# A change to a kernel

A Trainium2 kernel in raw Bass. Each change is traced through the code before it is run; then its result is given, and at the end why.

## The inputs

From the reference program:

~~~python
D_MODEL = 1024
BATCH = 1
SEQ = 1024
DEPTH = 2
DEC_BATCH = 8
DEC_SEQ = 8
PAST_LEN = 1024
PAGE_SIZE = 128
N_EVEN = (DEPTH + 1) // 2
N_ODD = DEPTH // 2
PLE_DIM = 256
D_FF = 4 * D_MODEL
HG_WIDTH = D_MODEL // 2
HG_HEADS = 4
HG_DK = HG_WIDTH // HG_HEADS
HG_DV = HG_DK
HG_CHUNK = 64
DA_WIDTH = D_MODEL - HG_WIDTH
DA_HEADS = 4
DA_DV = DA_WIDTH // DA_HEADS
DA_DH = DA_DV // 2
DA_QK = DA_HEADS * 2 * DA_DH
Q_BLOCK = 128
IN_SPLITS = [HG_WIDTH, 2 * HG_WIDTH, 3 * HG_WIDTH, 4 * HG_WIDTH,
             4 * HG_WIDTH + DA_QK, 4 * HG_WIDTH + 2 * DA_QK]
IN_COLS = 4 * HG_WIDTH + 2 * DA_QK + DA_WIDTH
RW_HEAD = 64
RW_HEADS = D_MODEL // RW_HEAD
RW_DECAY_LORA = 64
RW_A_LORA = 64
RW_V_LORA = 32
RW_GATE_LORA = 160
ALPHA = (2.0 * DEPTH) ** 0.25
BETA = (8.0 * DEPTH) ** -0.25
LN_EPS = 1e-5
RMS_EPS = 1e-6
GN_EPS = 64e-5
F_MIN = 1e-30
NEG_BIG = -1e30
kernel_name = 'hybrid_hgrn2_diffattn_rwkv7_step'
~~~

The reference program's inputs, by name, type and shape:

~~~text
x_prompt: float32 [1, 1024, 1024]
x_sample: float32 [8, 8, 1024]
cache_k: float32 [1, 80, 128, 4, 2, 64]
cache_v: float32 [1, 80, 128, 4, 128]
state_hgrn: float32 [1, 8, 4, 128, 128]
state_wkv: float32 [1, 8, 16, 64, 64]
state_shift: float32 [1, 8, 1024]
page_table: int32 [8, 8]
p_prompt: float32 [2, 1, 1024, 256]
p_sample: float32 [2, 8, 8, 256]
w_in_even: float32 [1, 1024, 3584]
w_out_even: float32 [1, 1024, 1024]
hg_lb_logits: float32 [1, 512]
hg_norm_g: float32 [1, 128]
da_lam_q1: float32 [1, 64]
da_lam_k1: float32 [1, 64]
da_lam_q2: float32 [1, 64]
da_lam_k2: float32 [1, 64]
da_norm_g: float32 [1, 128]
rw_mix: float32 [1, 6, 1024]
rw_w_r: float32 [1, 1024, 1024]
rw_w_k: float32 [1, 1024, 1024]
rw_w_v: float32 [1, 1024, 1024]
rw_w_o: float32 [1, 1024, 1024]
rw_w0: float32 [1, 1024]
rw_w1: float32 [1, 1024, 64]
rw_w2: float32 [1, 64, 1024]
rw_a0: float32 [1, 1024]
rw_a1: float32 [1, 1024, 64]
rw_a2: float32 [1, 64, 1024]
rw_v0: float32 [0, 1024]
rw_v1: float32 [0, 1024, 32]
rw_v2: float32 [0, 32, 1024]
rw_g1: float32 [1, 1024, 160]
rw_g2: float32 [1, 160, 1024]
rw_k_k: float32 [1, 1024]
rw_k_a: float32 [1, 1024]
rw_r_k: float32 [1, 16, 64]
rw_lnx_g: float32 [1, 1024]
rw_lnx_b: float32 [1, 1024]
ln1_g: float32 [2, 1024]
ln1_b: float32 [2, 1024]
ln2_g: float32 [2, 1024]
ln2_b: float32 [2, 1024]
mlp_up: float32 [2, 1024, 4096]
mlp_down: float32 [2, 4096, 1024]
ple_proj: float32 [2, 256, 1024]
ple_gate: float32 [2, 1024, 1024]
~~~

## The kernel

This version passes the check below. Parts that the changes do not touch are left out, as marked.

~~~python
import math
from contextlib import ExitStack
import concourse.bass as bass
from concourse import mybir
F32 = mybir.dt.float32
F32R = mybir.dt.float32r
BF16 = mybir.dt.bfloat16
I32 = mybir.dt.int32
ALU = mybir.AluOpType
ACT = mybir.ActivationFunctionType
AX = mybir.AxisListType
P = 128
D = 1024
KT = D // P
TP = 1024
NSEQ, LSEQ = 8, 8
TS = NSEQ * LSEQ
T = TP + TS
BLKS = TP // P
HEADS = 4
# ... lines 21 to 26 left out
SPANS = [(0, 512), (512, 512), (1024, TS)]
CUTS = [(0, 364), (364, 364), (728, 360)]
SLOTS = 6
BANK = 512
NEG = -1e30
LEVELS = 7
KV_SLOTS = 5
CH = 64
# ... lines 35 to 41 stand in the diff
    "mlp1": (4, 16, 16), "ple1": (4, 4, 4),
}
def before(stage, count):
    total = 0
    for name, sizes in STAGES.items():
        if name == stage:
            return total
        total += count(name, *sizes)
# ... lines 50 to 52 left out
def unit(stage, i, u):
    _, _, per = STAGES[stage]
    slots = SLOTS if stage == "in" else 2
    slot = u % slots
    base = before(stage, lambda s, t, j, n: t * in_slot(s, slot, n))
    return slot, i * in_slot(stage, slot, per) + (base + u // slots)
def job(stage, i, j):
# ... lines 60 to 66 stand in the diff
    base = before(stage, lambda s, t, n, u: 0 if s in ("in", "lora") else t * n)
    return i * per + (base + j)
# ... lines 69 to 85 left out
def trunk_program(nc, a, o):
    with ExitStack() as ctx:
        def sb(name, cols, dt=F32, rows=P):
# ... lines 89 to 91 left out
        xa = sb("xa", KT * T)
# ... lines 93 to 97 left out
        ring = sb("ring", SLOTS * 1024)
        ident = sb("ident", P)
        ones = sb("ones", P)
# ... lines 101 to 114 left out
        ps = ctx.enter_context(nc.psum_tensor("ps", [P, 8 * BANK], F32))
        EPS_LN, EPS_RMS, EPS_GN, TEN_LN2, NLAM, LAMC = (cst[:, n:n + 1] for n in range(6))
        def xs(t, k, lo=0, n=T):
            return t[:, k * T + lo:k * T + lo + n]
        def blocks(t, width=P):
            return t[:, 0:BLKS * width].rearrange("p (n c) -> p n c", c=width)
        def carve(start, sizes, of=None):
            of = big if of is None else of
            got, at = {}, start
            for name, cols in sizes:
                got[name] = of[:, at:at + cols]
                at += cols
            return got
        e = carve(KT * T, [("QH", T), ("GH", T), ("HG", T), ("T1", T),
                           ("FH", T), ("QB", T), ("EB", T), ("ML", LEVELS * T),
# ... lines 130 to 136 stand in the diff
        xin = big[:, 0:9 * D]
        prow = e["SC"][:, 0:256]
        lamv = e["GM"][:, 0:256]
        pl = carve(8 * T, [("ROWS", 9 * PLE)])
# ... lines 141 to 172 left out
        w_land = [sem(f"w_land{s}") for s in range(SLOTS)]
        w_used = [sem(f"w_used{s}") for s in range(SLOTS)]
        job_done = sem("job_done")
        job_free = [sem(f"job_free{q}") for q in range(2)]
        (in_rows, in_x, in_misc, consts, par_tr, par_ok, xt_done, xt_copied, lam_ok,
# ... lines 178 to 181 left out
         srinv, attn_done, kv_used) = (sem(n) for n in (
# ... lines 183 to 210 left out
        def pset(q, lo=0, n=T, r0=0, r1=P):
            return ps[r0:r1, q * 3 * BANK + lo:q * 3 * BANK + lo + n]
# ... lines 213 to 217 left out
        def bank(b, n=BANK, lo=0, r0=0, r1=P):
            return ps[r0:r1, b * BANK + lo:b * BANK + lo + n]
        def group_pair(name, pair):
            g0, g1 = pair
# ... lines 222 to 228 stand in the diff
            eng.wait_ge(hg_stored, 32 * i + 32)
            eng.sem_inc(passed, 1)
# ... lines 231 to 243 left out
        def _(sp):
# ... lines 245 to 248 left out
            for half, rows in ((0, rows0), (1, rows1)):
                at = 0
                for src, n in rows:
                    flat = src.flatten().rearrange("(r c) -> r c", c=P)
                    sp.dma_start(prow[at:at + n, half * P:(half + 1) * P], flat).then_inc(in_rows, 16)
# ... lines 254 to 259 left out
            sp.dma_start(xin[0:TS, BLKS * D:9 * D], a["x_sample"].rearrange("b t c -> (b t) c")).then_inc(in_x, 16)
            def load_unit(stage, i, u, src, kt=KT, width=P):
                slot, used = unit(stage, i, u)
                sp.wait_ge(w_used[slot], used + 1)
                dst = ring[:, slot * 1024:slot * 1024 + kt * width].rearrange("p (k c) -> p k c", c=width)
# ... lines 265 to 271 stand in the diff
                    sp.wait_ge(attn_done, i)
                sp.dma_start(e["S0"].rearrange("p (b v) -> p b v", v=P),
                             a["state_hgrn"][0][:, bass.ds(i, 1)].rearrange("b a k v -> k (a b) v")
                             ).then_inc(s0_land, 16)
            def load_kv(i):
                load_pages(sp, i, 0, kv_land)
            sp.wait_ge(in_misc, 5 * 16)
            load_in(0, range(7))
            load_s0(0)
            with sp.Fori(0, HEADS - 1) as i:
                load_in(i + 1, range(SLOTS))
                load_kv(i)
                load_s0(i + 1)
                load_in(i + 1, range(SLOTS, 7))
            load_kv(HEADS - 1)
            def load_square(stage, src):
                with sp.Fori(0, STAGES[stage][0]) as i:
                    for j in range(4):
                        load_unit(stage, i, j, src[:, bass.ds(i * 512 + j * P, P)])
            def load_mlp(layer):
# ... lines 292 to 302 left out
                with sp.Fori(0, 4) as i:
                    for j in range(2):
                        cols = bass.ds(i * 256 + j * P, P)
# ... lines 306 to 350 left out
            for b in range(9):
                n = P if b < BLKS else TS
                dst = o["y_prompt"][0][b * P:(b + 1) * P, :] if b < BLKS else \
                    o["y_sample"].rearrange("b t c -> (b t) c")
                sp.wait_ge(y_rows, b + 1)
                sp.dma_start(dst, yout[0:n, b * D:(b + 1) * D]).then_inc(y_stored, 16)
            sp.wait_ge(y_stored, 9 * 16)
            sp.wait_ge(shift_stored, 2 * 16)
            sp.wait_ge(kv_stored, HEADS * 4 * 16)
            sp.wait_ge(hg_stored, HEADS * 2 * 16)
            sp.wait_ge(wkv_stored, KT * 2 * 16)
        @block.gpsimd
        def _(pool):
# ... lines 364 to 415 left out
            with pool.Fori(0, HEADS) as i:
# ... lines 417 to 423 left out
                for name, t in (("k", e["KO"]), ("v", e["DV"])):
# ... lines 425 to 427 left out
                    pool.dma_start(ds_[:, bass.ds(i * P, P)], t[0:TS, 1024:1152]).then_inc(kv_stored, 16)
# ... lines 429 to 511 left out
        def _(act):
            def f(out, in_, func, **kw):
                return act.activation(out, in_, func, **kw)
            for q in range(2):
                act.drain().then_inc(job_free[q], 1)
# ... lines 517 to 522 left out
            for k in range(KT):
                act.wait_ge(xt_done, k + 1)
                f(xs(xa, k), pset(k % 2), ACT.Copy).then_inc(xt_copied, 1)
            def rsqrt_mean(dst, src, n, eps):
                f(dst, src, ACT.Ln, scale=1.0 / n, bias=eps)
                act.drain()
                return f(dst, dst, ACT.Exp, scale=-0.5)
            def by_block(dst, q):
                f(dst[:, 0:1024], pset(q, 0, 1024), ACT.Copy)
                return f(dst[0:TS, 1024:1152], pset(q, 1024, P, 0, TS), ACT.Copy)
            act.wait_ge(lam_ok, 1)
# ... lines 534 to 559 stand in the diff
                f(e["T1"], e["T1"], ACT.Exp).then_inc(hg_exp, 1)
                for lv in range(LEVELS):
                    act.wait_ge(hg_pre, i * 10 + 4 + lv)
# ... lines 563 to 587 stand in the diff
                    n = (qb + 1) * P
                    act.wait_ge(nmax_ok, i * 8 + qb + 1)
                    if qb:
                        act.wait_ge(wtr_done, i * 12 + (qb if qb < 5 else 2 * qb - 4))
                    f(e["P0"][:, 0:n], bank(3, n), ACT.Exp, scale=0.125, bias=small[:, 26:27],
                      accum_out=small[:, 28:29])
# ... lines 594 to 599 stand in the diff
                        if g == 0 and qb:
# ... lines 601 to 606 stand in the diff
                        act.wait_ge(sqk_done, i * 16 + 2 * b - 1)
                    f(e["KTS"][:, 0:512], bank(6), ACT.Copy).then_inc(kta_ok, 1)
                act.wait_ge(s_nmax, i + 1)
                f(e["P0"], pset(1), ACT.Exp, scale=0.125, bias=small[:, 31:32], accum_out=small[:, 32:33])
                act.drain().then_inc(s_probs, 1)
                act.wait_ge(swt_done, i + 1)
# ... lines 613 to 623 stand in the diff
                    f(ln[f"SQ{k}"], xs(src, k), ACT.Square).then_inc(ln_sq, 1)
                split_w(stage, 0, 0)
                if n % 2:
                    split_w(stage, 0, 1, 256)
                    act.wait_ge(pt_tr, n)
                    f(xs(pt_hi, 0), pset(0), ACT.Copy).then_inc(xhi_ok, 1)
                act.wait_ge(ln_var, n + 1)
                rsqrt_mean(ln["RSTD"], pset(1), D, EPS_LN).then_inc(ln_rstd, 1)
                for k in range(KT):
                    act.wait_ge(ln_y, 8 * n + k + 1)
                    f(xs(x_hi if n % 2 == 0 else h_hi, k), xs(xa, k), ACT.Identity,
                      bias=par[:, b + k:b + k + 1]).then_inc(xhi_ok, 1)
                for k in range(KT):
                    act.wait_ge(xlo_ok, split_base(f"norm{n}") + k + 1)
                    f(xs(xa, k), xs(xa, k), ACT.Identity, bias=par[:, b + k:b + k + 1]).then_inc(ln_done, 1)
            def split_w(stage, i, j, cols=1024):
                slot, used = unit(stage, i, j)
                act.wait_ge(w_land[slot], used * 16 + 16)
                act.wait_ge(job_done, job(stage, i, j)[2] - 1)
                f(w_hi[j % 2][:, 0:cols], ring[:, slot * 1024:slot * 1024 + cols], ACT.Copy).then_inc(whi_ok, 1)
            def square(stage, hi, src):
                split_w(stage, 0, 0)
                for k in range(KT):
                    f(xs(hi, k), xs(src, k), ACT.Copy).then_inc(xhi_ok, 1)
                for t in range(1, KT):
                    split_w(stage, t // 4, t % 4)
            def mlp(layer):
                stage = f"mlp{layer}"
                def trip(i, final):
                    for j in range(1, 2 * KT + 1):
# ... lines 654 to 657 left out
                        if j <= KT:
                            t = j - 1
                            q, used, n = job(stage, i, t)
                            act.wait_ge(job_done, n + 1)
# ... lines 662 to 664 left out
                            last.then_inc(job_free[q], 1)
                            act.drain().then_inc(relu_ok, 1)
                            act.wait_ge(hid_ok, i * 8 + (32 * layer + t + 1))
                            f(xs(h_hi, t), hidden, ACT.Copy).then_inc(hhi_ok, 1)
# ... lines 669 to 673 left out
                for t in range(KT):
                    if t + 1 < KT:
                        split_w(stage, (t + 1) // 2, (t + 1) % 2 * 2)
                    q, used, n = job(stage, t // 2, t % 2 * 2)
                    act.wait_ge(job_done, n + 1)
# ... lines 679 to 681 left out
                    last.then_inc(job_free[q], 1)
# ... lines 683 to 685 left out
            act.wait_ge(attn_done, HEADS)
# ... lines 687 to 696 left out
            for j, (dst, src, func) in enumerate((
                    (hid_wa[0:64, :], (0, 64), ACT.Tanh), (hid_wa[64:P, :], (64, P), ACT.Copy),
                    (hid_g1, (0, P), ACT.Sigmoid), (hid_g2[0:32, :], (0, 32), ACT.Sigmoid))):
                q, used, n = job("lora", 0, j)
                act.wait_ge(job_done, n + 1)
                for from_, lo, n in pieces(q, *src):
                    last = f(like(dst[:, lo:lo + n], lo), from_, func)
                last.then_inc(job_free[q], 1)
            act.drain().then_inc(lora_ok, 1)
            act.wait_ge(shift_stored, 32)
            def evacuate(m, name, i, j):
                q, used, n = job(name, i, j)
                act.wait_ge(job_done, n + 1)
# ... lines 710 to 712 left out
                last.then_inc(job_free[q], 1)
# ... lines 714 to 716 left out
            for m, name in enumerate("rkv"):
                split_w(name, 0, 0)
                for k in range(KT):
                    act.wait_ge(xm_ok, 3 + m * KT + k + 1)
                    f(xs(r_hi, k), xs(mixed[1], k), ACT.Copy).then_inc(xhi_ok, 1)
# ... lines 722 to 791 left out
            def inverse(i, n=None):
                act.wait_ge(ws_tr, i + 1)
                f(w["ST0"], bank(5), ACT.Copy).then_inc(ws_ok, 1)
                for lv in range(1, RWL):
                    if lv < 3:
                        act.wait_ge(x_done, i * 10 + x_at(lv, -1))
                        f(w["X"][:, 1024:1088], bank(4, CH, CH), ACT.Copy)
                        f(w["XT"][:, 1024:1088], bank(4, CH, 2 * CH), ACT.Copy).then_inc(x_ok, 1)
# ... lines 800 to 808 left out
            def states(i, n=None):
                act.wait_ge(tu_done, i * 3 + 1)
                f(gs_tu, bank(4, P).rearrange("p (m c) -> p m c", m=2), ACT.Copy).then_inc(tu_ok, 1)
                act.wait_ge(tu_done, i * 3 + 2)
                f(g_tu[0], bank(2, 1024).rearrange("p (n m c) -> p n m c", m=2, c=CH), ACT.Copy).then_inc(tu_ok, 1)
                if n is not None:
                    exponents(n)
                for c in range(NCH):
# ... lines 817 to 820 left out
                    f(w["S"][:, (c + 1) * CH:(c + 2) * CH], bank(c % 2, CH, c // 2 * CH), ACT.Identity,
                      scale=small[:, 40 + c:41 + c]).then_inc(st_ok, 1)
# ... lines 823 to 826 left out
                f(w["YS"][:, TP:T], bank(7, TS), ACT.Copy).then_inc(ev_ok, 1)
# ... lines 828 to 830 left out
                f(w["SO"][:, 512:576], bank(6, CH), ACT.Copy).then_inc(ev_ok, 1)
                f(w["SO"][:, 0:512], bank(4), ACT.Copy).then_inc(ev_ok, 1)
# ... lines 833 to 862 left out
        def _(v):
            def tt(out, x, y, op):
                return v.tensor_tensor(out, x, y, op)
# ... lines 866 to 892 left out
            v.drain()
            seqs = lambda t: t[:, TP:T].rearrange("p (b s) -> p b s", s=LSEQ)
# ... lines 895 to 905 stand in the diff
                v.tensor_scalar(e["EB"], e["FH"], 1e-30, 2.0 ** 50, ALU.max, ALU.mult)
                v.drain()
# ... lines 908 to 914 stand in the diff
                v.drain().then_inc(hg_pre, 1)
                b8 = blocks(e["GH"])
                tt(blocks(e["T1"]), b8[:, :, P - 1:P].broadcast_to([P, BLKS, P]), b8, ALU.subtract)
                tt(seqs(e["T1"]), seqs(e["GH"])[:, :, 7:8].broadcast_to([P, NSEQ, LSEQ]), seqs(e["GH"]), ALU.subtract)
# ... lines 919 to 923 left out
                for lv in range(LEVELS):
                    lo, up, m, n = halves(e["GH"], lv)
                    mlo, mup, _, _ = halves(e["ML"][:, lv * T:(lv + 1) * T], lv)
                    mid = lo[:, :, m - 1:m].broadcast_to([P, n, m])
# ... lines 928 to 939 stand in the diff
                v.drain().then_inc(hg_ready, 1)
                for blk in range(9):
                    r, nl, t = (P, 8, P) if blk < BLKS else (TS, 4, TS)
                    v.wait_ge(gram_done, i * 9 + blk + 1)
# ... lines 944 to 964 left out
                for b in range(NSEQ):
                    at = TP + b * LSEQ + LSEQ - 1
# ... lines 967 to 970 left out
                v.wait_ge(rinv_ok, i + 1)
                tt(e["QH"], pset(0), e["T1"], ALU.mult)
                v.drain()
                v.scalar_tensor_tensor(out=lo8[:, bass.ds(i * T, T)], in0=e["QH"], scalar=par[:, 248:249],
                                       in1=e["HG"], op0=ALU.mult, op1=ALU.mult)
                v.drain().then_inc(hg_done, 1)
# ... lines 977 to 982 left out
                    v.tensor_copy(qp[rows, :, 64 * c:64 * c + 8], seqs(e["DQ"])[rows])
                    v.tensor_copy(qa[rows, 64 * c:64 * c + 64], e["DQ"][rows, TP:T])
                v.drain().then_inc(qp_ok, 1)
                for qb in range(BLKS):
                    n = (qb + 1) * P
                    v.wait_ge(qk_done, i * 8 + qb + 1)
# ... lines 989 to 997 left out
                    v.wait_ge(probs_ok, i * 8 + qb + 1)
# ... lines 999 to 1002 left out
                    v.tensor_scalar(e["P1"][:, 0:n], e["P1"][:, 0:n], small[:, 35:36], None, ALU.mult)
                    v.drain()
                    v.scalar_tensor_tensor(out=e["P1"][:, 0:n], in0=e["P0"][:, 0:n], scalar=small[:, 34:35],
                                           in1=e["P1"][:, 0:n], op0=ALU.mult, op1=ALU.add)
# ... lines 1007 to 1026 left out
                v.wait_ge(srinv, i + 1)
                tt(e["P1"], pset(0), e["P0"], ALU.mult)
                v.drain()
                v.tensor_scalar(lo8[:, bass.ds(i * T + 4 * T, T)], e["P1"], par[:, 249:250], 1.0 - LAM_INIT,
                                ALU.mult, ALU.mult)
                v.memset(qa[:, 0:64], 0.0)
                v.drain().then_inc(attn_done, 1)
            def split_w(stage, i, j, cols=1024):
                slot, used = unit(stage, i, j)
                v.wait_ge(whi_ok, halved(stage, i, j) + 1)
                tt(w_lo[j % 2][:, 0:cols], ring[:, slot * 1024:slot * 1024 + cols], w_hi[j % 2][:, 0:cols].bitcast(F32),
                   ALU.subtract).then_inc(w_used[slot], 1)
                v.drain().then_inc(wlo_ok, 1)
            def residual(stage, res, src, hi, lo):
# ... lines 1041 to 1045 left out
                for t in range(KT):
                    if t + 1 < KT:
                        split_w(stage, (t + 1) // 4, (t + 1) % 4)
                    q, used, n = job(stage, t // 4, t % 4)
# ... lines 1050 to 1059 left out
            def norm(n, src, g, b, stage):
# ... lines 1061 to 1068 left out
                if n % 2:
                    split_w(stage, 0, 1, 256)
                    base = split_base(f"pt{n // 2}")
# ... lines 1072 to 1091 left out
            def mlp(layer):
                stage = f"mlp{layer}"
                v.memset(z_scale, ALPHA)
                def trip(i, final):
                    v.drain().then_inc(hlo_ok, 1)
                    for j in range(1, 2 * KT + 1):
# ... lines 1098 to 1113 left out
                        if t >= KT:
                            q, used, n = job(stage, i, t)
# ... lines 1116 to 1133 left out
                for t in range(KT):
                    if t + 1 < KT:
                        split_w(stage, (t + 1) // 2, (t + 1) % 2 * 2)
                    q, used, n = job(stage, t // 2, t % 2 * 2 + 1)
# ... lines 1138 to 1165 left out
            for n, m in enumerate((1, 4, 5)):
                if n >= 2:
                    v.wait_ge(xm_used, n - 1)
                for k in range(KT):
                    at = 64 + m * 8 + k
# ... lines 1171 to 1173 left out
            for n, m in enumerate((0, 2, 3)):
# ... lines 1175 to 1177 left out
                for k in range(KT):
                    at = 64 + m * 8 + k
# ... lines 1180 to 1250 left out
            def level_mask(i, lv, h):
                v.wait_ge(p1_done, i * 9 + (2 * lv + 1 + (h >= 0) if lv < 3 else lv + 4))
                lm = lmask[:, lv * CH:(lv + 1) * CH]
                dst = "P1" if lv else "X"
# ... lines 1255 to 1260 left out
            def chunks(n, p=None):
# ... lines 1262 to 1274 left out
                if p is not None:
# ... lines 1276 to 1282 left out
                    tt(xa[:, bass.ds(p * T, T)], w["YS"], w["GT"], ALU.mult).then_inc(rw_out, 1)
# ... lines 1284 to 1300 left out
            def states(i, n=None):
# ... lines 1302 to 1312 left out
                tt(w["QT"][:, 0:TP], bank(2, 1024), w["QT"][:, 0:TP], ALU.add).then_inc(mhq_ok, 1)
# ... lines 1314 to 1358 left out
        def _(pe):
            def mm(out, lhsT, rhs, start=True, stop=True):
                return pe.matmul(out, lhsT, rhs, start=start, stop=stop, skip_group_check=True)
            def warm(b, n):
                for _ in range(n):
                    mm(bank(b, P), ones[:, :], ident[:, :])
            for s in range(SLOTS):
                pe.drain().then_inc(w_used[s], 1)
# ... lines 1367 to 1369 left out
            pe.transpose(bank(6, 126, P), prow[0:126, P:2 * P], ident[0:126, 0:126]).then_inc(par_tr, 1)
            pe.wait_ge(in_x, 32)
            for k in range(KT):
                if k >= 2:
                    pe.wait_ge(xt_copied, k - 1)
                for b in range(9):
                    n = P if b < BLKS else TS
                    last = pe.transpose(pset(k % 2, b * P, n), xin[0:n, b * D + k * P:b * D + (k + 1) * P],
                                        ident[0:n, 0:n])
                last.then_inc(xt_done, 1)
            pe.wait_ge(xt_copied, KT)
# ... lines 1381 to 1388 stand in the diff
                    pe.wait_ge(w_land[slot], before_ * 16 + 16)
                    for k in range(kts):
                        for out, lo, n in spans:
                            last = mm(out, ring[:, slot * 1024 + k * width:slot * 1024 + k * width + m],
                                      xs(rhs, g * KT + k, lo, n), g == 0 and k == 0,
                                      g == n_units - 1 and k == kts - 1)
# ... lines 1395 to 1412 stand in the diff
                return last
            def rows_of(q, src):
                for b in range(9):
# ... lines 1416 to 1433 stand in the diff
                        at = (lv - 1) * T + blk * P
                        lhsT = e["FH"][:, blk * P:blk * P + n] if lv == 0 else ml[:, at:at + n]
# ... lines 1436 to 1446 stand in the diff
                last.then_inc(u_done, 1)
                pe.wait_ge(vm_ok, i + 1)
# ... lines 1449 to 1457 stand in the diff
                    if c:
                        last = mm(o_, e["SS"][:, c * P:(c + 1) * P], e["QB"][:, c * P:(c + 1) * P], False, True)
                mm(pset(0, TP, TS), e["VH"][0:TS, 1024:1152], e["SC"][0:TS, TP:T], True, False)
                for b in range(NSEQ):
                    at = TP + b * LSEQ
# ... lines 1463 to 1478 stand in the diff
                    n = (qb + 1) * P
                    for c, bk in ((0, 3), (1, 6)):
                        rows = slice(64 * c, 64 * c + 64)
                        for lo in range(0, n, BANK):
                            m = min(BANK, n - lo)
                            last = mm(bank(bk, m, lo), e["DQ"][rows, qb * P:(qb + 1) * P], e["DK"][rows, lo:lo + m])
                    last.then_inc(qk_done, 1)
                scores(0)
# ... lines 1487 to 1493 stand in the diff
                        if qb or g:
                            pe.wait_ge(wt_ok, i * 12 + done + g)
# ... lines 1496 to 1507 stand in the diff
                    per = len(range(s, 16, KV_SLOTS))
                    for land in (kv_land[s], kv_odd_land[s]):
                        pe.wait_ge(land, i * (64 * per) + 64 * (n // KV_SLOTS + 1))
                    return kv_slot(n)
                for b in range(NSEQ):
# ... lines 1513 to 1521 left out
                    for g in range(2):
                        pe.wait_ge(kta_ok if g == 0 else ktd_ok, i * 8 + b + 1)
                        last = mm(bank(3 + g), e["QP"][:, b * P:(b + 1) * P], e["KTS"][:, g * 512:(g + 1) * 512],
                                  b == 0, b == NSEQ - 1)
# ... lines 1526 to 1531 stand in the diff
                    last = mm(bank(6, 64, n * 64, 0, m), e["P0"][:, n * P:n * P + m], qa[:, 0:64])
                last.then_inc(swt_done, 1)
                pe.wait_ge(swt_ok, i + 1)
                mm(pset(0, TP, TS), e["DV"][0:TS, 1024:1152], e["WTS"][0:TS, 512:576], True, False)
                for b in range(NSEQ):
                    kv = landed(NSEQ + b)
                    for g in range(PAGES):
                        at = TP + b * LSEQ
                        last = mm(pset(0, at, LSEQ), kv[:, g * P:(g + 1) * P],
                                  e["WTS"][:, g * 64 + b * 8:g * 64 + b * 8 + 8], False, b == 7 and g == 7)
                    last.then_inc(kv_used, 1)
# ... lines 1543 to 1549 stand in the diff
                pe.wait_ge(wlo_ok, halved(stage, i, j) + 1)
                for k in range(kts):
# ... lines 1552 to 1559 left out
                last.then_inc(job_done, 1)
# ... lines 1561 to 1565 left out
            def norm(n):
                pe.wait_ge(ln_acc, n + 1)
                wide(0, ones[:, :], accum).then_inc(ln_mean, 1)
# ... lines 1569 to 1611 left out
            pe.transpose(bank(7, P, 0, 0, 72), rows4[3][:, 0:72], ident[:, :]).then_inc(sg_tr, 1)
# ... lines 1613 to 1627 left out
            for q, s in ((0, "v"), (1, "v")):
                used = job("rout", 0, q)[1]
                pe.wait_ge(job_free[q], used + 1)
# ... lines 1631 to 1675 left out
            def gram(blk):
                for m in range(2):
                    for h, q in tiles:
                        c, at = blk * P + q * CH, blk % 2 * 256 + m * P
# ... lines 1680 to 1999 left out
~~~

## The check

Each version is built for the chip and then run in the instruction-level simulator with its race detector on. The run must end, and the outputs must be finite and agree with the reference within bounds. A version can fail by a data race, a semaphore race, a deadlock, NaN or inf, wrong values, a read of memory that it has not written, or a refusal by the build. The simulator fills memory that was never written with NaN and refuses most reads of bytes that still belong to an earlier tile. The race detector takes semaphore waits and drains, with what follows from them, as order. Queue order serves between TensorE's matmuls and transposes, except in the row-tile case below; on another engine it does not order a compute instruction's write after an earlier compute instruction's read, whatever the distance. It also counts as data races, when nothing orders them, two engines on one PSUM bank and 32-partition quadrant, reads included; two matmuls from different row tiles of one tiling mode into one bank and quadrant; and two Pool instructions in which different Q7 cores both read or both write the same 16 partitions, the cores being counted from each operand's start partition. A wait on an engine's compute instruction covers its earlier compute instructions. Most reads of SBUF or PSUM bytes last written under another tensor's name are refused, padding included.

## Change 1, to the kernel above

~~~diff
--- before.py
+++ after.py
@@ -35,7 +35,7 @@
 NCH = TP // CH
 RWL = 6
 STAGES = {
-    "in": (4, 7, 7), "out": (2, 4, 4),
+    "in": (4, 13, 7), "out": (2, 4, 4),
     "mlp0": (4, 16, 16), "ple0": (4, 4, 4),
     "lora": (1, 4, 4), "r": (2, 4, 4), "k": (2, 4, 4), "v": (2, 4, 4),
     "rout": (2, 4, 4),
@@ -60,7 +60,7 @@
     _, per, _ = STAGES[stage]
     q = j % 2
     in_trip = len(range(q, per, 2))
-    base = before(stage, lambda s, t, n, u: t * len(range(q, n, 2)))
+    base = before(stage, lambda s, t, n, u: 0 if s == "in" else t * len(range(q, n, 2)))
     return q, i * in_trip + (base + j // 2), i * per + (before(stage, lambda s, t, n, u: t * n) + j)
 def halved(stage, i, j):
     _, per, _ = STAGES[stage]
@@ -130,7 +130,7 @@
                            ("VH", 1152), ("SC", T), ("GM", 1024), ("S0", 1024),
                            ("DQ", T), ("DK", T), ("DV", 1152), ("RM", T), ("MK", 1024), ("KO", 1152)])
         e.update(carve((KT + 7) * T, [("SS", 1152), ("KDT", 1152), ("VM", 1024), ("SN", 1024)]))
-        e.update(carve((KT + 4) * T, [("P0", T), ("P1", T), ("WT", 1024), ("QP", T), ("KV", 3 * 1024),
+        e.update(carve((KT + 5) * T, [("P0", T), ("P1", T), ("WT", 1024), ("QP", T), ("KV", 3 * 1024),
                                       ("KTS", 1024), ("WTS", 576)]))
         lo8 = big[:, 0:KT * T]
         mixed = [big[:, KT * T:2 * KT * T], big[:, 2 * KT * T:3 * KT * T]]
@@ -222,7 +222,7 @@
             return w[name][:, 0:1024].rearrange("p (g c) -> p g c", c=256)[:, g0:g1 + 1:g1 - g0]
         def kv_slot(n):
             s = n % KV_SLOTS
-            at = s * 1024 if s < 3 else KT * T + (s - 3) * 1024
+            at = s * 1024 if s < 3 else (KT + 1) * T + (s - 3) * 1024
             return (e["KV"] if s < 3 else big)[:, at:at + 1024]
         def load_pages(eng, i, odd, land):
             eng.wait_ge(hg_done, i + 1)
@@ -265,7 +265,7 @@
                 sp.dma_start(dst, src.rearrange("(k p) c -> p k c", p=P)).then_inc(w_land[slot], 16)
             def load_in(i, jobs):
                 for j in jobs:
-                    part = (0, 1, 3, 2, 4, 5, 6)[j]
+                    part = (1, 0, 3, 2, 4, 5, 6)[j]
                     load_unit("in", i, j, a["w_in_even"][0][:, bass.ds(i * P + part * 512, P)])
             def load_s0(i):
                 if not isinstance(i, int) or i:
@@ -534,26 +534,20 @@
             f(small[:, 20:22], small[:, 18:20], ACT.Exp)
             f(small[:, 12:16], small[:, 8:12], ACT.Exp)
             act.drain().then_inc(lam_ok, 1)
-            with act.Fori(0, HEADS) as i:
-                def job_is_done(j):
-                    q, used, n = job("in", i, j)
-                    act.wait_ge(job_done, n + 1)
-                    return q
-                q = job_is_done(0)
-                f(e["T1"], pset(q), ACT.Sigmoid).then_inc(in_evac, 1)
-                q = job_is_done(1)
-                f(e["FH"], pset(q), ACT.Sigmoid).then_inc(job_free[q], 1)
-                act.drain().then_inc(in_evac, 1)
-                q = job_is_done(2)
-                f(e["HG"], pset(q), ACT.Sigmoid).then_inc(job_free[q], 1)
-                act.drain().then_inc(in_evac, 1)
+            def in_done(i, p):
+                act.wait_ge(job_done, i * 13 + (p + 1))
+            def first(i, p, b):
+                lo, n = CUTS[p % 3]
+                in_done(i, p)
+                f(e["QH" if p // 3 else "FH"][:, lo:lo + n], bank(b, n, 64), ACT.Copy).then_inc(in_evac, 1)
+            def head(i, more):
+                act.drain()
+                f(e["FH"], e["FH"], ACT.Sigmoid).then_inc(hg_exp, 1)
+                f(e["ML"][:, 6 * T:7 * T], e["QH"], ACT.Sigmoid).then_inc(hg_exp, 1)
                 act.wait_ge(hg_pre, i * 10 + 1)
                 f(e["T1"], e["T1"], ACT.Ln)
                 f(e["EB"], e["EB"], ACT.Ln)
                 act.drain().then_inc(hg_exp, 1)
-                q = job_is_done(3)
-                by_block(e["VH"], q).then_inc(job_free[q], 1)
-                act.drain().then_inc(in_evac, 1)
                 act.wait_ge(hg_pre, i * 10 + 2)
                 f(e["EB"], e["GH"], ACT.Exp).then_inc(hg_exp, 1)
                 act.wait_ge(hg_pre, i * 10 + 3)
@@ -563,25 +557,34 @@
                     n = T if lv < 3 else TP
                     t = e["ML"][:, lv * T:lv * T + n]
                     f(t, t, ACT.Exp).then_inc(hg_exp, 1)
-                q = job_is_done(4)
-                f(e["DQ"], pset(q), ACT.Copy).then_inc(job_free[q], 1)
-                act.drain().then_inc(in_evac, 1)
-                q = job_is_done(5)
-                f(e["DK"], pset(q), ACT.Copy).then_inc(job_free[q], 1)
-                act.drain().then_inc(in_evac, 1)
-                q = job_is_done(6)
-                by_block(e["DV"], q).then_inc(job_free[q], 1)
-                act.drain().then_inc(in_evac, 1)
+                in_done(i, 6)
+                f(e["HG"][:, 0:1024], bank(6, 1024), ACT.Sigmoid)
+                f(e["HG"][:, 1024:T], bank(5, TS, 64), ACT.Sigmoid).then_inc(in_evac, 1)
+                in_done(i, 7)
+                by_block(e["VH"], 0).then_inc(in_evac, 1)
+                in_done(i, 8)
+                f(e["DQ"], pset(1), ACT.Copy).then_inc(in_evac, 1)
+                in_done(i, 9)
+                f(e["DK"], pset(0), ACT.Copy).then_inc(in_evac, 1)
                 act.wait_ge(kdt_done, i + 1)
                 by_block(e["KDT"], 1)
                 act.drain().then_inc(kdt_ok, 1)
+                in_done(i, 10)
+                f(e["DV"][:, 0:512], bank(0), ACT.Copy).then_inc(in_evac, 1)
+                in_done(i, 11)
+                f(e["DV"][0:TS, 1024:1152], bank(1, P, 0, 0, TS), ACT.Copy).then_inc(in_evac, 1)
+                in_done(i, 12)
+                f(e["DV"][:, 512:1024], bank(5), ACT.Copy).then_inc(in_evac, 1)
                 act.wait_ge(o_done, i + 1)
                 f(e["QH"], pset(0), ACT.Square).then_inc(o_sq, 1)
+                act.wait_ge(ko_done, i + 1)
+                f(e["KO"][:, 0:1024], bank(6, 1024), ACT.Copy)
+                f(e["KO"][0:TS, 1024:1152], bank(5, P, 64, 0, TS), ACT.Copy)
+                act.drain().then_inc(ko_ok, 1)
                 act.wait_ge(ss_done, i + 1)
                 rsqrt_mean(e["T1"], pset(1), P, EPS_RMS).then_inc(rinv_ok, 1)
-                act.wait_ge(ko_done, i + 1)
-                by_block(e["KO"], 1)
-                act.drain().then_inc(ko_ok, 1)
+                if more:
+                    first(i + 1, 0, 2)
                 act.wait_ge(hg_done, i + 1)
                 act.wait_ge(hg_stored, 32 * i + 32)
                 for qb in range(BLKS):
@@ -594,6 +597,8 @@
                     f(e["P1"][:, 0:n], bank(6, n), ACT.Exp, scale=0.125, bias=small[:, 27:28],
                       accum_out=small[:, 29:30])
                     act.drain().then_inc(probs_ok, 1)
+                    if more and qb in (2, 4, 6):
+                        first(i + 1, qb // 2, 2)
                     for g in range(1 if qb < 4 else 2):
                         m = min(4, qb + 1 - 4 * g) * P
                         act.wait_ge(wtr_done, i * 12 + (qb if qb < 5 else 2 * qb - 4) + g + 1)
@@ -601,6 +606,8 @@
                             act.wait_ge(pv_done, i * 8 + qb)
                         f(e["WT"][:, g * 512:g * 512 + m], bank(5, m), ACT.Copy)
                         act.drain().then_inc(wt_ok, 1)
+                if more:
+                    first(i + 1, 4, 2)
                 for b in range(NSEQ):
                     act.wait_ge(ktr_done, i * 16 + 2 * b + 1)
                     if b:
@@ -613,11 +620,18 @@
                 f(e["WTS"][:, 0:512], bank(6), ACT.Copy)
                 f(e["WTS"][0:TS, 512:576], bank(7, 64, 0, 0, TS), ACT.Copy)
                 act.drain().then_inc(swt_ok, 1)
+                if more:
+                    first(i + 1, 5, 2)
                 act.wait_ge(so_done, i + 1)
                 f(e["P1"], pset(0), ACT.Square).then_inc(so_sq, 1)
                 act.wait_ge(sss_done, i + 1)
                 rsqrt_mean(e["P0"], pset(1), P, EPS_RMS).then_inc(srinv, 1)
                 act.wait_ge(kv_stored, 64 * i + 64)
+            for p in range(6):
+                first(0, p, p)
+            with act.Fori(0, HEADS - 1) as i:
+                head(i, True)
+            head(HEADS - 1, False)
             def norm(n, src, b, stage):
                 for k in range(KT):
                     act.wait_ge(ln_xc, 8 * n + k + 1)
@@ -895,11 +909,8 @@
             with v.Fori(0, HEADS) as i:
                 v.tensor_copy(cur[:, 0:1], small[:, bass.ds(i, 1)])
                 v.tensor_copy(cur[:, 1:2], small[:, bass.ds(i + 4, 1)])
-                v.wait_ge(in_evac, i * 7 + 1)
-                q, _, _ = job("in", 0, 0)
-                tt(e["QH"], e["T1"], pset(q), ALU.mult).then_inc(job_free[q], 1)
-                v.drain()
-                v.wait_ge(in_evac, i * 7 + 2)
+                v.drain()
+                v.wait_ge(hg_exp, i * 12 + 1)
                 v.tensor_scalar(e["FH"], e["FH"], cur[:, 1:2], cur[:, 0:1], ALU.mult, ALU.add)
                 v.drain()
                 v.tensor_scalar(e["T1"], e["FH"], 2.0 ** -50, None, ALU.max)
@@ -908,7 +919,9 @@
                 v.tensor_scalar(e["EB"], e["EB"], 1.0, None, ALU.min)
                 v.tensor_scalar(e["FH"], e["FH"], -1.0, 1.0, ALU.mult, ALU.add)
                 v.drain().then_inc(hg_pre, 1)
-                v.wait_ge(hg_exp, i * 10 + 1)
+                v.wait_ge(hg_exp, i * 12 + 2)
+                tt(e["QH"], e["QH"], e["ML"][:, 6 * T:7 * T], ALU.mult)
+                v.wait_ge(hg_exp, i * 12 + 3)
                 tt(e["QB"], e["T1"], e["EB"], ALU.add)
                 v.drain()
                 v.tensor_tensor_scan(e["GH"], e["RM"], e["QB"], 0.0, ALU.mult, ALU.add)
@@ -928,12 +941,12 @@
                     tt(mup, up, mid, ALU.subtract)
                     tt(mlo, mid, lo, ALU.subtract)
                     v.drain().then_inc(hg_pre, 1)
-                v.wait_ge(hg_exp, i * 10 + 2)
+                v.wait_ge(hg_exp, i * 12 + 4)
                 tt(e["QB"], e["QH"], e["EB"], ALU.mult)
-                v.wait_ge(hg_exp, i * 10 + 3)
+                v.wait_ge(hg_exp, i * 12 + 5)
                 tt(e["T1"], e["T1"], e["FH"], ALU.mult)
                 for lv in range(LEVELS):
-                    v.wait_ge(hg_exp, i * 10 + 4 + lv)
+                    v.wait_ge(hg_exp, i * 12 + 6 + lv)
                     mlo, mup, _, _ = halves(e["ML"][:, lv * T:(lv + 1) * T], lv)
                     tt(mup, mup, halves(e["QH"], lv)[1], ALU.mult)
                     tt(mlo, mlo, halves(e["FH"], lv)[0], ALU.mult)
@@ -1381,8 +1394,7 @@
             def project(stage, i, j, units, rhs, kts=KT, m=P, row=0, width=P, release=True):
                 q, used, _ = job(stage, i, j)
                 pe.wait_ge(job_free[q], used + 1)
-                spans = [(pset(q, lo, n), lo, n) for lo, n in SPANS] if stage == "in" else [
-                    (bank(3 * q + b, n, 0, row, row + m), lo, n) for b, (lo, n) in enumerate(CUTS)]
+                spans = [(bank(3 * q + b, n, 0, row, row + m), lo, n) for b, (lo, n) in enumerate(CUTS)]
                 n_units = len(units)
                 for g, u in enumerate(units):
                     slot, before_ = unit(stage, i, u)
@@ -1395,18 +1407,43 @@
                     if release:
                         last.then_inc(w_used[slot], 1)
                 (pe.drain() if release else last).then_inc(job_done, 1)
-            def project_rows(stage, i, j, u, lhs):
-                q, used, _ = job(stage, i, j)
-                pe.wait_ge(job_free[q], used + 1)
-                slot, before_ = unit(stage, i, u)
-                pe.wait_ge(w_land[slot], before_ * 16 + 16)
-                for b in range(9):
-                    n = P if b < BLKS else TS
-                    for k in range(KT):
-                        last = mm(pset(q, b * P, P, 0, n), xs(lhs, k, b * P, n),
-                                  ring[:, slot * 1024 + k * P:slot * 1024 + (k + 1) * P], k == 0, k == KT - 1)
-                last.then_inc(w_used[slot], 1)
+            def landed_in(i, pos):
+                slot, used = unit("in", i, pos)
+                pe.wait_ge(w_land[slot], used * 16 + 16)
+            def in_part(i, pos, k):
+                slot = unit("in", i, pos)[0]
+                return ring[:, slot * 1024 + k * P:slot * 1024 + (k + 1) * P]
+            def used_in(i, pos, last):
+                last.then_inc(w_used[unit("in", i, pos)[0]], 1)
                 pe.drain().then_inc(job_done, 1)
+            def first(i, p, b, k0=0, k1=KT):
+                pos, c = divmod(p, 3)
+                lo, n = CUTS[c]
+                if k0 == 0:
+                    if i:
+                        pe.wait_ge(in_evac, 13 * i + p)
+                    if c == 0:
+                        landed_in(i, pos)
+                for k in range(k0, k1):
+                    last = mm(bank(b, n, 64), in_part(i, pos, k), xs(xa, k, lo, n), k == 0, k == KT - 1)
+                if k1 == KT:
+                    if c == 2:
+                        used_in(i, pos, last)
+                    else:
+                        last.then_inc(job_done, 1)
+            def wide_in(i, pos, spans, at=0, to=3 * KT):
+                if at == 0:
+                    landed_in(i, pos)
+                for n in range(at, to):
+                    out, (lo, cols) = spans[n % 3], SPANS[n % 3]
+                    last = mm(out, in_part(i, pos, n // 3), xs(xa, n // 3, lo, cols), n < 3, n >= 3 * KT - 3)
+                if to == 3 * KT:
+                    used_in(i, pos, last)
+            def rows_part(i, pos, b, out):
+                n = P if b < BLKS else TS
+                for k in range(KT):
+                    last = mm(out, xs(xa, k, b * P, n), in_part(i, pos, k), k == 0, k == KT - 1)
+                return last
             def wide(q, lhsT, rhs, start=True, stop=True):
                 for lo, n in SPANS:
                     last = mm(pset(q, lo, n), lhsT, rhs[:, lo:lo + n], start, stop)
@@ -1416,18 +1453,27 @@
                     n = P if b < BLKS else TS
                     last = pe.transpose(pset(q, b * P, P, 0, n), src[:, b * P:b * P + n], ident[:, :])
                 return last
-            with pe.Fori(0, HEADS) as i:
-                for j in range(7):
-                    if j in (3, 6):
-                        project_rows("in", i, j, j, xa)
-                    else:
-                        project("in", i, j, [j], xa)
-                pe.wait_ge(in_evac, i * 7 + 7)
+            for p in range(6):
+                first(0, p, p)
+            for i in range(HEADS):
+                more = i + 1 < HEADS
+                pe.wait_ge(in_evac, 13 * i + 6)
+                wide_in(i, 2, (bank(6), bank(7), bank(5, TS, 64)))
+                if i:
+                    pe.wait_ge(attn_done, i)
+                landed_in(i, 3)
+                for b in range(9):
+                    last = rows_part(i, 3, b, pset(0, b * P, P, 0, P if b < BLKS else TS))
+                used_in(i, 3, last)
+                wide_in(i, 4, (bank(3), bank(4), bank(5, TS)))
                 pe.wait_ge(hg_ready, i + 1)
+                pe.wait_ge(in_evac, 13 * i + 8)
                 ml = e["ML"]
                 for blk in range(9):
                     n, nl = (P, 8) if blk < BLKS else (TS, 4)
                     bk = 3 if blk % 2 else 6
+                    if blk == 1:
+                        pe.wait_ge(in_evac, 13 * i + 9)
                     if blk >= 2:
                         pe.wait_ge(gram_used, i * 9 + blk - 1)
                     for lv in range(nl):
@@ -1436,11 +1482,15 @@
                         rhs = e["QH"][:, blk * P:blk * P + n] if lv == 0 else ml[:, at:at + n]
                         last = mm(bank(bk, n, lv * P, 0, n), lhsT, rhs)
                     last.then_inc(gram_done, 1)
-                warm(0, 3)
+                    wide_in(i, 5, (bank(0), bank(1), bank(2, TS)), blk * 8 // 3, (blk + 1) * 8 // 3)
                 pe.wait_ge(gram_used, i * 9 + 8)
                 rows_of(1, e["T1"]).then_inc(kdt_done, 1)
+                pe.wait_ge(in_evac, 13 * i + 10)
+                landed_in(i, 6)
+                for b in range(4):
+                    last = rows_part(i, 6, b, bank(0, P, b * P))
+                last.then_inc(job_done, 1)
                 pe.wait_ge(gram_used, i * 9 + 9)
-                warm(0, 7)
                 pe.wait_ge(kdt_ok, i + 1)
                 for c in range(BLKS):
                     last = mm(bank(6, P, c * P), e["KDT"][:, c * P:(c + 1) * P], e["VH"][:, c * P:(c + 1) * P])
@@ -1449,9 +1499,13 @@
                 for g in range(2):
                     last = mm(bank(3 + g), e["KDT"][0:TS, 1024:1152], e["VM"][0:TS, g * 512:(g + 1) * 512])
                 last.then_inc(us_done, 1)
-                warm(0, 10)
+                rows_part(i, 6, 8, bank(1, P, 0, 0, TS)).then_inc(job_done, 1)
+                for b in range(4, BLKS):
+                    last = rows_part(i, 6, b, bank(5, P, (b - 4) * P))
+                used_in(i, 6, last)
                 pe.wait_ge(states_ok, i + 1)
                 pe.wait_ge(s0_land, 16 * i + 16)
+                pe.wait_ge(in_evac, 13 * i + 12)
                 for c in range(BLKS):
                     o_ = pset(0, c * P, P)
                     last = mm(o_, e["VH"][:, c * P:(c + 1) * P], e["SC"][:, c * P:(c + 1) * P], True, c == 0)
@@ -1463,16 +1517,19 @@
                     last = mm(pset(0, at, LSEQ), e["S0"][:, b * P:(b + 1) * P], e["QB"][:, at:at + LSEQ],
                               False, b == NSEQ - 1)
                 last.then_inc(o_done, 1)
-                warm(5, 6)
+                pe.wait_ge(in_evac, 13 * i + 13)
+                for b in range(BLKS):
+                    pe.transpose(bank(6, P, b * P), e["DK"][:, b * P:(b + 1) * P], ident[:, :])
+                pe.transpose(bank(5, P, 64, 0, TS), e["DK"][:, TP:T], ident[:, :]).then_inc(ko_done, 1)
                 pe.wait_ge(o_sq, i + 1)
                 pe.wait_ge(sn_ok, i + 1)
                 wide(1, ones[:, :], e["QH"]).then_inc(ss_done, 1)
-                warm(6, 16)
+                if more:
+                    first(i + 1, 0, 2)
+                else:
+                    warm(2, 16)
                 pe.wait_ge(rinv_ok, i + 1)
-                rows_of(1, e["DK"]).then_inc(ko_done, 1)
-                warm(6, 7)
                 pe.wait_ge(ko_ok, i + 1)
-                pe.wait_ge(hg_done, i + 1)
                 def scores(qb):
                     if qb:
                         pe.wait_ge(probs_ok, i * 8 + qb)
@@ -1487,7 +1544,10 @@
                 for qb in range(BLKS):
                     if qb + 1 < BLKS:
                         scores(qb + 1)
-                    warm(2, 8 if qb == 0 else 3)
+                    if more:
+                        first(i + 1, 1 + qb // 2, 2, qb % 2 * 4, qb % 2 * 4 + 1)
+                    else:
+                        warm(2, 3)
                     pe.wait_ge(w_ok, i * 8 + qb + 1)
                     done = qb if qb < 5 else 2 * qb - 4
                     for g in range(1 if qb < 4 else 2):
@@ -1496,12 +1556,19 @@
                         for n in range(4 * g, min(4 * g + 4, qb + 1)):
                             last = pe.transpose(bank(5, P, (n - 4 * g) * P), e["P1"][:, n * P:(n + 1) * P], ident[:, :])
                         last.then_inc(wtr_done, 1)
-                    warm(2, 2)
+                    if more:
+                        first(i + 1, 1 + qb // 2, 2, qb % 2 * 4 + 1, qb % 2 * 4 + 2)
+                    else:
+                        warm(2, 2)
                     pe.wait_ge(wt_ok, i * 12 + done + (1 if qb < 4 else 2))
+                    if qb == 0:
+                        pe.wait_ge(hg_done, i + 1)
                     for n in range(qb + 1):
                         last = mm(pset(0, qb * P, P), e["DV"][:, n * P:(n + 1) * P], e["WT"][:, n * P:(n + 1) * P],
                                   n == 0, n == qb)
                     last.then_inc(pv_done, 1)
+                    if more:
+                        first(i + 1, 1 + qb // 2, 2, qb % 2 * 4 + 2, qb % 2 * 4 + 4)
                 pe.wait_ge(qp_ok, i + 1)
                 def landed(n):
                     s = n % KV_SLOTS
@@ -1526,6 +1593,8 @@
                         if b == NSEQ - 1 and g == 1:
                             last = mm(bank(5, 64), qa[:, :], e["DK"][:, TP:T])
                         last.then_inc(sqk_done, 1)
+                if more:
+                    first(i + 1, 5, 2)
                 pe.wait_ge(s_comb, i + 1)
                 for n in range(9):
                     m = P if n < BLKS else TS
@@ -1543,7 +1612,7 @@
                 pe.drain().then_inc(so_done, 1)
                 pe.wait_ge(so_sq, i + 1)
                 wide(1, ones[:, :], e["P1"]).then_inc(sss_done, 1)
-                pe.wait_ge(attn_done, i + 1)
+            pe.wait_ge(attn_done, HEADS)
             def dense(stage, i, j, hi, lo, kts=KT, ready=None, read=None):
                 q, used, _ = job(stage, i, j)
                 pe.wait_ge(job_free[q], used + 1)
~~~

### Trace

1. The diff, in order.
 - `STAGES["in"]` becomes (4, 13, 7): 13 jobs and 7 units per head. `job` now drops "in" from its base.
 - The carve of P0, P1, WT, QP, KV, KTS, WTS moves from (KT+4)*T to (KT+5)*T. `kv_slot` 3 and 4 move from KT*T to (KT+1)*T.
 - `load_in` swaps parts 0 and 1.
 - ScalarE: `first` copies CUTS pieces to FH or QH, `head` replaces the loop body, and `in_evac` counts 13 per head.
 - VectorE: `hg_exp` goes from 10 to 12 per head, and QH is multiplied by ML level 6.
 - TensorE: `first`, `wide_in`, `rows_part`, a Python loop over heads, and next-head projections in place of warms.

2. Semaphore counts. `in_evac` per head: six `first`, then HG, VH, DQ, DK, DV three times, which is 13. Head i+1's six come inside head i after its 13, so they are numbers 13(i+1)+1..6. TensorE `first(i+1,p)` waits `in_evac` 13(i+1)+p: p=0 needs all 13 of head i, p=1 one more. This is consistent. `job_done`: six from `first`, `wide_in` 2 (7th), rows 3 (8th), `wide_in` 4 (9th), 5 (10th), and job 6 as three: 11, 12, 13. ScalarE `in_done(i,p)` waits 13i+p+1. This is consistent; the total is 52, as 4*13.

3. `job` for later stages. The n base includes in: 4*13=52, matching `job_done`. The `job_free` base excludes in: the initial drain gives 1 and no in job increments it, so "out" waits used+1=1. `before` for `w_used` uses `in_slot`, whose units remain 7; `unit` takes `_, _, per`. In `halved`, `_, per, _` is used, but its base skips "in". `unit` base multiplies `t * in_slot(s, slot, n)` where the left-out `before` passes `*sizes`, so n is the third by position. This closes on the printed signature `lambda s, t, j, n`.

4. Part order. Position 0 is now part 1 (FH) and position 1 part 0 (QH). `first` writes `"QH" if p // 3 else "FH"`, so positions 0..2 go to FH. Position 2 is part 3 (HG), position 3 part 2 (VH), 4 DQ, 5 DK, 6 DV, as before.

5. `first` banks: `bank(b, n, 64)`, columns 64..428, within 512. For the first head b=p, banks 0..5. HG: banks 6, 7, and bank 5 at column 0..64? The call is `bank(5, TS, 64)`, n=64, lo=64, after `in_evac` 6, so bank 5's `first` copy is done. ScalarE reads `bank(5, TS, 64)`; `bank(6, 1024)` spans 6 and 7. `wide_in` 4 writes banks 3, 4, `bank(5, TS)` while ScalarE may still be reading HG from bank 5 at columns 64..128. Does the PE wait for HG evacuation first? After the wait `in_evac 13i+6` come `wide_in` 2, rows 3 into pset(0) (banks 0 to 2), then `wide_in` 4 with no `in_evac 13i+7` wait. Bank 5, all quadrants: TensorE writes against ScalarE's read of HG.

6. Is something transitive closing it? `rows_part` for position 3 waits only `landed_in(i,3)` and, for i>0, `attn_done` i. `wide_in` 4 waits `landed_in(i,4)`, `w_land` of slot 4. SyncE loaded that slot after `w_used[4]`, an initial drain or an earlier head's TensorE use. For head 0 it does not depend on ScalarE's HG. Units: slot = u % 6, so position 4 is slot 4 and position 6 is slot 0, reloaded after position 0 is used. No landing implies HG's copy. The waits ahead of `wide_in` 4 in a head are thus `in_evac` 6, `w_land[2]`, for i>0 `attn_done` i, `w_land[3]`, `w_land[4]`.

7. When does ScalarE read bank 5? `head(0)` first does drain, two Sigmoids, waits `hg_pre` 1, Ln, Ln, waits `hg_pre` 2 and 3, then levels to `hg_pre` 10, and only then `in_done(i, 6)` and the two HG reads. TensorE meanwhile runs `wide_in` 2, 72 rows matmuls and `wide_in` 4. So `wide_in` 4's n=2, 5, ... matmuls into `bank(5, TS)` may well run while, or before, ScalarE reads `bank(5, TS, 64)`.
 Question: does overwriting hurt the value? The columns are disjoint (0..64 against 64..128), and TensorE's `start=True` clears bits only, as the Trainium skill's PSUM page says, so HG's data stays. The remaining matter is the same-bank access: the page says disjoint columns of one bank × quadrant still collide, and the check counts it as a race.

8. The order in the other direction: could ScalarE's reads be ordered after `wide_in` 4? `in_done(i,6)` waits `job_done` 7, raised after `wide_in` 2 by `pe.drain()`, not by `wide_in` 4 (count 9). The pointer `hg_pre` counts come from VectorE, which waits on `hg_exp` from ScalarE, not on TensorE here. Nothing printed orders the two. `bank(5, TS)` with b*BANK = 5*512: both in bank 5. pset(1) is banks 3..5, with `e["DQ"]` read from `pset(1)` including 1024..1088, i.e. bank 5 columns 0..64, consistent with the suspicion.

9. Remaining places. Bank 2: `wide_in` 5 uses `bank(2, TS)` after `in_evac` 8 (VH read); fine. Gram banks 3 and 6: blk 0 on bank 6 waits `in_evac` 8, past HG; blk 1 on bank 3 waits 9, past DQ. Then KDT into pset(1) follows gram. DV blocks 4..7 write bank 5 after `kdt_ok`; fine. KO in banks 6, 7, 5 waits `in_evac` 13; `rinv` pset(1) is written by `wide(1, ...)` after `sn_ok` and `o_sq`, while KO's bank 5 is read by ScalarE. `wide(1)` writes `pset(1, 1024, 64)`, bank 5 columns 0..64, and the KO copy reads bank 5 columns 64..192, rows 0..64. TensorE waits `o_sq`, which precedes the KO copy on ScalarE, and `sn_ok`, a VectorE signal whose line is left out; `ko_ok` is waited only after `wide(1)`. This is the same kind of overlap.

10. SBUF moves. `first(i+1)` writes FH while head i runs attention; FH occupies (KT+4)T..(KT+5)T, which the carve shift to KT+5 now avoids. QH at KT*T is avoided by `kv_slot`'s shift to (KT+1)*T; slots 3 and 4 then span 2048 columns over GH and HG. QH is written by `first(i+1, 3)` and beyond, after `so_sq`'s predecessors on this head; QH's last reader, `wide(1)`, ended before `rinv_ok`. Growth of T columns at the end falls inside ML (7T from (KT+7)T), since P0..WTS take 2T + 1024 + T + 3072 + 1024 + 576.

11. Weighing. Steps 5 to 8 leave TensorE writes to bank 5 and ScalarE's HG read of bank 5 with no wait in either direction, in every head. The detector judges by order, not timing, so it holds on all schedules. Deadlock was not found in the counts of step 2. The forecast is a bank conflict between `wide_in(i, 4, ...)` and the HG copy, with KO against `wide(1)` as a second candidate.

Verdict before the run: it fails with a data race (chance of passing: 6 in 100).

### Result

The version failed with a data race.

~~~text
PsumBankConflict: PSUM bank conflict (core 0): PE WRITE(ps) and the earlier Activation READ(ps) both use PSUM bank 5, partitions 0-31, and nothing orders them: the earlier instruction is Activation instruction #33 and engine PE is only synchronized with Activation instructions through #18.
Prior Instruction I-4509 : ACT Activation out=[dt.float32@big_set+11904:[[34816, 128], [1, 64]]] in=[dt.float32@ps_set+2624:[[4096, 128], [1, 64]], 0, 1, 0] func=ActivationFunctionType.Sigmoid  update:S[in_evac]++1
Current Instruction I-9370 :  PE Matmult out=[dt.float32@ps_set+2560:[[4096, 128], [1, 64]]] in=[dt.float32@xa_set+1024:[[8704, 128], [1, 64]], dt.float32@ring_set+4096:[[6144, 128], [1, 128]]] start_tensor_calc=True stop_tensor_calc=False tile_size=(128, 128) tile_position=(0, 0) 
~~~

## Trying a fix

Step 5 found this: Activation #33 reads HG at column 2624, `bank(5, TS, 64)`; `wide_in(i, 4, ...)` writes 2560, `bank(5, TS)`. PE has synchronized only through #18. The repair must make PE wait for `in_evac` 13i+7, and order the like overlaps in banks 5 and 2.

~~~diff
--- before.py
+++ after.py
@@ -585,5 +585,5 @@
                 rsqrt_mean(e["T1"], pset(1), P, EPS_RMS).then_inc(rinv_ok, 1)
                 if more:
-                    first(i + 1, 0, 2)
+                    first(i + 1, 0, 7)
                 act.wait_ge(hg_done, i + 1)
                 act.wait_ge(hg_stored, 32 * i + 32)
@@ -989,4 +989,5 @@
                 v.drain().then_inc(hg_done, 1)
                 v.wait_ge(hg_stored, 32 * i + 32)
+                v.wait_ge(hg_stored, 32 * i + 32)
                 v.memset(e["QP"], 0.0)
                 v.drain()
@@ -1459,4 +1460,6 @@
                 more = i + 1 < HEADS
                 pe.wait_ge(in_evac, 13 * i + 6)
+                if i:
+                    pe.wait_ge(srinv, i)
                 wide_in(i, 2, (bank(6), bank(7), bank(5, TS, 64)))
                 if i:
@@ -1466,4 +1469,5 @@
                     last = rows_part(i, 3, b, pset(0, b * P, P, 0, P if b < BLKS else TS))
                 used_in(i, 3, last)
+                pe.wait_ge(in_evac, 13 * i + 7)
                 wide_in(i, 4, (bank(3), bank(4), bank(5, TS)))
                 pe.wait_ge(hg_ready, i + 1)
@@ -1524,11 +1528,11 @@
                 pe.wait_ge(o_sq, i + 1)
                 pe.wait_ge(sn_ok, i + 1)
+                pe.wait_ge(ko_ok, i + 1)
                 wide(1, ones[:, :], e["QH"]).then_inc(ss_done, 1)
                 if more:
-                    first(i + 1, 0, 2)
+                    first(i + 1, 0, 7)
                 else:
-                    warm(2, 16)
+                    warm(6, 16)
                 pe.wait_ge(rinv_ok, i + 1)
-                pe.wait_ge(ko_ok, i + 1)
                 def scores(qb):
                     if qb:
@@ -1602,4 +1606,6 @@
                 last.then_inc(swt_done, 1)
                 pe.wait_ge(swt_ok, i + 1)
+                if more:
+                    pe.wait_ge(in_evac, 13 * i + 19)
                 mm(pset(0, TP, TS), e["DV"][0:TS, 1024:1152], e["WTS"][0:TS, 512:576], True, False)
                 for b in range(NSEQ):
~~~

The `in_evac` wait closes the HG overlap, `ko_ok` the KO one, `srinv` the one across heads. Bank 7 keeps `first(i + 1, 0, ...)` off VectorE's `pset(0)` read; 13i+19 guards bank 2 before the sample product. QP now covers SS from column 1024, likely still being stored, hence `hg_stored`. Each added wait precedes nothing its signal needs, so no deadlock is expected. Unprinted bank readers or SBUF overlaps remain the main risk. Chance of passing: 72 in 100.

The patched version passed the check.

The run confirms the patch as a whole, which was not run on a chip. The `in_evac` 13i+7 wait cures the reported race; no run tested the other hunks alone. The added `hg_stored` wait on VectorE repeats the line just above it, `v.wait_ge(hg_stored, 32 * i + 32)`, which the failing version already had. It adds no order, so the patch did not need it for `QP`. Given up are, among others, the overlaps of `wide_in(i, 4, ...)` with the HG read and of `wide(1, ...)` with the KO copy; next-head projection during attention stays.

## Why change 1 failed

The rule: two engines on one bank and quadrant need order. It comes from the check; the Trainium skill's PSUM page adds that even disjoint columns collide, with an error and wrong data. Before the change, `project` waited on `job_free[q]`, which the HG sigmoid raised. The change dropped both for the "in" jobs. A chip is at risk whenever the two overlap in time; that was not run.

The trace in hindsight. The forecast was right, and steps 5 to 8 decided it.

Step 10 is false where it says "QH's last reader, `wide(1)`, ended before `rinv_ok`". VectorE later writes and reads QH, in `tt(e["QH"], pset(0), e["T1"], ALU.mult)` and the product into `lo8`. ScalarE's wait on `hg_done` is what protects QH.

Step 3 leans on the left-out `in_slot`. It is false where it calls `before` left out: its line `total += count(name, *sizes)` is printed. Step 4's "positions 0..2 go to FH" is false: pieces `p` 0 to 2, all of position 0, go to FH.

Step 9 left `sn_ok` open as an order for the KO copy. It cannot serve: the kernel before the change waited for `sn_ok` before it made the KO rows, so a `sn_ok` that needed `ko_ok` would have deadlocked there. The patched version waits for `ko_ok` before `wide(1, ...)`.

The trace missed at least three more overlaps. `first(i + 1, 0, 2)` writes bank 2 unordered with VectorE's read of `pset(0)`, as does `warm(2, 16)` in the last head; the patched version uses banks 7 and 6. The next head's `wide_in(i, 2, ...)` writes bank 5 while ScalarE may read `pset(1)` for `srinv`. ScalarE's `first(i + 1, 5, 2)` reads bank 2 after `swt_ok`, on which TensorE starts to write there. The patched version adds a wait for each of the last two. No run reported any of these.

To carry over. When per-job free semaphores are replaced by one evacuation count and jobs share a PSUM bank at different columns, check for each matmul that its wait reaches the count raised by the last read of that bank by another engine.
